# A change to a kernel

A Trainium2 kernel in Tile for eight cores. Each change is traced through the code before it is run; then its result is given, and at the end why.

## The inputs

From the reference program:

~~~python
D_MODEL = 1024
BATCH = 1
SEQ = 512
DEPTH = 2
N_META = 16
N_EVEN = (DEPTH + 1) // 2
N_ODD = DEPTH // 2
S5_WIDTH = D_MODEL // 2
S5_GROUP = 16
S5_GROUPS = S5_WIDTH // S5_GROUP
S5_STATE = 64
S5_DT_MIN = 0.001
S5_DT_MAX = 0.1
SB_HEAD_DIM = 64
SB_WIDTH = D_MODEL // 2
SB_HEADS = SB_WIDTH // SB_HEAD_DIM
SB_BLOCK = 128
HG_WIDTH = D_MODEL
HG_DK = 128
HG_HEADS = HG_WIDTH // HG_DK
HG_DV = HG_WIDTH // HG_HEADS
HG_CHUNK = 64
D_FF = 4 * D_MODEL
IN_AB = S5_WIDTH + 3 * SB_WIDTH
IN_C = 4 * HG_WIDTH
ALPHA = (2.0 * DEPTH) ** 0.25
BETA = (8.0 * DEPTH) ** -0.25
LN_EPS = 1e-5
RMS_EPS = 1e-6
kernel_name = 'hybrid_s5_stickbreak_hgrn2_deepnorm_meta'
~~~

The reference program's inputs, by name, type and shape, before any split over the cores:

~~~text
x: bfloat16 [1, 512, 1024]
meta: bfloat16 [16, 1024]
w_in_ab: bfloat16 [1, 1024, 2048]
s5_lam_re: bfloat16 [1, 32, 64]
s5_lam_im: bfloat16 [1, 32, 64]
s5_log_dt: bfloat16 [1, 32]
s5_b_re: bfloat16 [1, 32, 64, 16]
s5_b_im: bfloat16 [1, 32, 64, 16]
s5_c_re: bfloat16 [1, 32, 16, 64]
s5_c_im: bfloat16 [1, 32, 16, 64]
s5_d: bfloat16 [1, 32, 16]
s5_w_glu: bfloat16 [1, 512, 512]
s5_b_glu: bfloat16 [1, 512]
w_out_ab: bfloat16 [1, 1024, 1024]
w_in_c: bfloat16 [1, 1024, 4096]
hgrn_gamma: bfloat16 [2, 1024]
hgrn_norm_g: bfloat16 [1, 1024]
w_out_c: bfloat16 [1, 1024, 1024]
ln_mix_g: bfloat16 [2, 1024]
ln_mix_b: bfloat16 [2, 1024]
mlp_w_up: bfloat16 [2, 1024, 4096]
mlp_b_up: bfloat16 [2, 4096]
mlp_w_down: bfloat16 [2, 4096, 1024]
mlp_b_down: bfloat16 [2, 1024]
ln_mlp_g: bfloat16 [2, 1024]
ln_mlp_b: bfloat16 [2, 1024]
~~~

## The kernel

This version passes the check below. Parts that the changes do not touch are left out, as marked.

~~~python
from types import SimpleNamespace
import math
from concourse import mybir
import concourse.bass as bass
F32 = mybir.dt.float32
BF = mybir.dt.bfloat16
AF = mybir.ActivationFunctionType
ALU = mybir.AluOpType
A8 = ("core_a", "core_b", "hbm")
GROUPS = [list(range(8))]
class InOrder:
    def __init__(self, tc, eng):
        self.tc, self.eng, self.on, self.last = tc, eng, False, None
    def __getattr__(self, name):
        f = getattr(self.eng, name)
        if not callable(f) or name == "preload_act_table_set":
            return f
        def call(*args, **kw):
            if self.on and self.last is not None:
                with self.tc.issue_after(self.last.ins):
                    op = f(*args, **kw)
            else:
                op = f(*args, **kw)
            if hasattr(op, "ins"):
                self.last = op
            return op
        return call
ALPHA = (2.0 * 2) ** 0.25
TWO_PI = 2.0 * math.pi
MAGIC = 1.5 * 2.0 ** 23
# ... lines 31 to 48 left out
def kernel(tc, ins, outs):
    nc = tc.nc
    V, S, P, T = InOrder(tc, nc.vector), InOrder(tc, nc.scalar), nc.gpsimd, InOrder(tc, nc.tensor)
    out = outs[0]
    ctx = []
    def enter(cm):
        ctx.append(cm)
        return cm.__enter__()
    sb = enter(tc.sbuf_pool(name="sb", bufs=1))
    pp = enter(tc.psum_pool(name="pp", bufs=8))
    def t(name, shape, dt=F32, tag=None, bufs=1):
        if tag:
            return sb.tile(shape, dt, name=name, tag=tag, bufs=bufs)
        return sb.tile(shape, dt, name=name)
    def ps(shape, dt=F32):
        return pp.tile(shape, dt, name="ps", tag="ps")
    def bc(ap, shape, axis):
        return ap.unsqueeze(axis).to_broadcast(shape)
    NT = (34, 32)
# ... lines 68 to 75 left out
    fin = [hB[a][:, 0:2048].rearrange("p (r f) -> p r f", r=8) for a in range(2)]
    sA = [t(f"sA{l}", [128, 8, 2 * NT[0]] if l == 0 else [128, 8, 64], BF) for l in range(2)]
    def hview(tile_, nt):
        return tile_[:, 0:64 * nt].rearrange("p (r k j) -> p r k j", r=8, k=8)
# ... lines 80 to 83 left out
    def gather(dst, src, pat="R p f -> S p R f"):
        sem = sems.pop()
        inc = cc.remote_dma_broadcast_einops(dst, src, remote_sem=sem, repeat=pat)
        cc.wait_inc(sem, inc, acquire=[dst])
    def exchange(dst, src, pat="R p S f -> S p R f"):
        sem = sems.pop()
        inc = cc.remote_dma_broadcast_einops(dst, src, remote_sem=sem, rearrange=pat)
        cc.wait_inc(sem, inc, acquire=[dst])
# ... lines 92 to 94 left out
    S.dma_start(out=x_own[64:66, :], in_=ins["meta"][:, :])
# ... lines 96 to 99 left out
    def load_ab(n, i):
        return nc.sync.dma_start(out=wab[:, :, n], in_=wab_in[:, :, i, bass.ds(pid * 64, 64)])
# ... lines 102 to 104 left out
    S.dma_start(out=prow[0:4, 0:64], in_=ins["s5_lam_re"][0])
    S.dma_start(out=prow[4:8, 0:64], in_=ins["s5_lam_im"][0])
    ldt = t("ldt", [128, 4], BF)
    S.dma_start(out=ldt[:], in_=ins["s5_log_dt"][0:1, :].to_broadcast([128, 4]))
# ... lines 109 to 121 left out
    loads = []
    small = [False]
    sync_dep = mybir.DependencyInfo(mybir.DependencyClass.Sync, mybir.DependencyReason.DATA)
    def queued(d):
        if len(loads) >= (3 if small[0] else 2):
            tc.add_manual_dep(d.ins, loads[-3 if small[0] else -2].ins.name, sync_dep, reason="bounded weight queue")
        loads.append(d)
    def load_rows(dst, src, n, step):
        for k in range(0, n, step):
            queued(nc.sync.dma_start(out=dst[:, k:k + step], in_=src.rearrange("(k p) f -> p k f", p=128)[:, k:k + step]))
# ... lines 132 to 134 left out
    P.affine_select(out=ident[:], in_=ones[:], pattern=[[-1, 128]], compare_op=ALU.is_equal,
                    fill=0.0, base=0, channel_multiplier=1)
    NJ = 17
# ... lines 138 to 149 left out
    P.affine_select(out=negL[:], in_=negones[:], pattern=[[-1, 128]], compare_op=ALU.is_ge,
                    fill=0.0, base=0, channel_multiplier=1)
# ... lines 152 to 154 left out
    P.affine_select(out=negm[:], in_=zer[:], pattern=[[1, 128]], compare_op=ALU.is_gt,
                    fill=-1e30, base=0, channel_multiplier=-1)
    causal = t("causal", [128, 128], BF)
    P.affine_select(out=causal[:], in_=ones[:], pattern=[[1, 128]], compare_op=ALU.is_ge,
                    fill=0.0, base=0, channel_multiplier=-1)
    eps_ln = t("eps_ln", [128, 1])
    V.memset(eps_ln[:], 1e-5)
    one_c = t("one_c", [128, 1])
    V.memset(one_c[:], 1.0)
    eps_rms = t("eps_rms", [128, 1])
    V.memset(eps_rms[:], 1e-6)
# ... lines 166 to 177 left out
        V.tensor_scalar(out=hb0[0][:, 4 * kh:4 * kh + 4, 32:34], in0=p0[:, :, 64:66], scalar1=ALPHA, scalar2=None,
                        op0=ALU.mult)
    warm = t("warm", [128, 512], BF)
    V.memset(warm[:], 0.0)
    def keep_warm(n, cols=512):
        w_ps = ps([128, cols])
        for _ in range(n):
            w_last = T.matmul(w_ps[:], lhsT=ident[:], rhs=warm[:, 0:cols], start=True, stop=True)
        return w_last
# ... lines 187 to 208 left out
    G = t("G", [128, 4, 15, 16], BF)
# ... lines 210 to 213 left out
        P.tensor_scalar(out=hb0[a][:, :, 0:32].rearrange("p (h k) j -> p h k j", h=2),
                        in0=hv[:, :, bass.ds(pb, 1), 0:128].rearrange("p h b (k j) -> p h (b k) j", j=32),
                        scalar1=ALPHA, scalar2=None, op0=ALU.mult)
# ... lines 217 to 233 left out
    NV = at
# ... lines 235 to 256 left out
    dt = t("dt", [128, 4])
    S.activation(out=dt[:], in_=ldt[:], func=AF.Exp)
    ea = t("ea", [128, NJ, 4])
    av = t("av", [128, 4])
    V.tensor_tensor(out=av[:], in0=lre, in1=dt[:], op=ALU.mult)
    qv = t("qv", [128, 4])
    V.tensor_tensor(out=qv[:], in0=lim, in1=dt[:], op=ALU.mult)
    V.tensor_scalar(out=qv[:], in0=qv[:], scalar1=1.0 / TWO_PI, scalar2=None, op0=ALU.mult)
    sh = [128, NJ, 4]
    V.tensor_tensor(out=ea[:], in0=bc(jj[:], sh, 2), in1=bc(av[:], sh, 1), op=ALU.mult)
    S.activation(out=ea[:], in_=ea[:], func=AF.Exp)
    th = t("th", [128, 4])
    S.activation(out=th[:], in_=av[:], func=AF.Tanh, scale=0.5)
    r8 = t("r8", [128, 4, 66], tag="X1", bufs=16)
    V.tensor_copy(r8[:], bc(ea[:, 8, :], [128, 4, 66], 2))
    V.memset(r8[:, :, 0:1], 0.0)
    def frac(dst, src, shape, nm):
        rnd = t("rnd_" + nm, shape, tag="X2", bufs=5)
        V.tensor_scalar(out=rnd[:], in0=src, scalar1=MAGIC, scalar2=MAGIC, op0=ALU.add, op1=ALU.subtract)
        return V.tensor_tensor(out=dst, in0=src, in1=rnd[:], op=ALU.subtract)
    tr = t("tr", [128, 35, 4])
    V.tensor_tensor(out=tr[:, 0:NJ], in0=bc(jj[:], sh, 2), in1=bc(qv[:], sh, 1), op=ALU.mult)
    V.tensor_scalar(out=tr[:, NJ:2 * NJ], in0=tr[:, 0:NJ], scalar1=0.25, scalar2=None, op0=ALU.add)
    V.tensor_scalar(out=tr[:, 34], in0=qv[:], scalar1=0.5, scalar2=None, op0=ALU.mult)
    frac(tr[:], tr[:], [128, 35, 4], "j")
    sc_ = t("sc_", [128, 35, 4])
    S.activation(out=sc_[:], in_=tr[:], func=AF.Sin, scale=TWO_PI)
    rt = t("rt", [128, 2, 4, 66], tag="X2", bufs=5)
    V.tensor_tensor(out=rt[:, 0], in0=bc(tr[:, 8], [128, 4, 66], 2), in1=bc(cidx[:], [128, 4, 66], 1), op=ALU.mult)
    V.tensor_scalar(out=rt[:, 1], in0=rt[:, 0], scalar1=0.25, scalar2=None, op0=ALU.add)
    rt_op = frac(rt[:], rt[:], [128, 2, 4, 66], "c")
    rot = t("rot", [128, 2, 4, 66], tag="X2", bufs=5)
    rot_act = S.activation(out=rot[:], in_=rt[:], func=AF.Sin, scale=TWO_PI)
    sinT, cosT = rot[:, 0], rot[:, 1]
    def vt(nm, a, b, op):
        o = t(nm, [128, 4])
        V.tensor_tensor(out=o[:], in0=a, in1=b, op=op)
        return o[:]
    omt = t("omt", [128, 4])
    V.tensor_scalar(out=omt[:], in0=th[:], scalar1=-0.5, scalar2=0.5, op0=ALU.mult, op1=ALU.add)
# ... lines 297 to 302 left out
    V.scalar_tensor_tensor(out=nre[:], in0=n2, scalar=-2.0, in1=n1, op0=ALU.mult, op1=ALU.add)
# ... lines 304 to 320 left out
    V.tensor_tensor(out=pc[:], in0=ea[:], in1=sc_[:, NJ:2 * NJ], op=ALU.mult)
# ... lines 322 to 324 left out
    def xin(k):
        return hv[:, k // 4, :, 32 * (k % 4):32 * (k % 4) + 32]
    def min_(k):
        return hv[:, k // 4, :, 128 + k % 4]
# ... lines 329 to 335 left out
    def project(p):
        for hf in range(2):
# ... lines 338 to 342 left out
            if p == 0:
                with tc.issue_after(rot_act.ins):
                    S.activation(out=qT[:, cs], in_=j_ps[0:64, :], func=AF.Copy, scale=0.125)
                    k_acts.append(S.copy(kT[:, cs], j_ps[64:128, :]))
            else:
                with tc.issue_after(cim_op.ins):
                    V.tensor_copy(uT[:, cs], j_ps[0:64, :])
# ... lines 350 to 353 left out
        if p == 0:
          with tc.issue_after(cim_op.ins):
            V.tensor_scalar(out=qT[:, 0:16], in0=m_ps[0][0:64, :], scalar1=0.125, scalar2=None, op0=ALU.mult)
            V.tensor_copy(kT[:, 0:16], m_ps[0][64:128, :])
        else:
            with tc.issue_after(cim_op.ins):
                V.tensor_copy(uT[:, 0:16], m_ps[1][0:64, :])
                uv_dve.append(V.tensor_copy(vT[64:128, 0:16], m_ps[1][64:128, :]))
        return last
    qk_last = project(0)
# ... lines 364 to 370 left out
        V.tensor_scalar(out=cr2[:, 0, 64:128], in0=crow[:, 64:128], scalar1=-1.0, scalar2=None, op0=ALU.mult)
        V.tensor_scalar(out=cr2[:, 1, 0:64], in0=crow[:, 64:128], scalar1=-1.0, scalar2=None, op0=ALU.mult)
        V.tensor_scalar(out=cr2[:, 1, 64:128], in0=crow[:, 0:64], scalar1=-1.0, scalar2=None, op0=ALU.mult)
# ... lines 374 to 383 left out
        V.tensor_scalar(out=bsw[0:64], in0=bst[64:128], scalar1=-1.0, scalar2=None, op0=ALU.mult)
# ... lines 385 to 397 left out
    V.tensor_tensor(out=bbs[:], in0=bst[:], in1=bc(cre, sh3, 2), op=ALU.mult)
    V.tensor_tensor(out=tmp[:], in0=bsw[:], in1=bc(cim, sh3, 2), op=ALU.mult)
    V.tensor_tensor(out=bbs[:], in0=bbs[:], in1=tmp[:], op=ALU.add)
    V.tensor_tensor(out=bbw[:], in0=bsw[:], in1=bc(cre, sh3, 2), op=ALU.mult)
    tmp2 = t("tmpb2", sh3)
    V.tensor_tensor(out=tmp2[:], in0=bst[:], in1=bc(cim, sh3, 2), op=ALU.mult)
    V.tensor_tensor(out=bbw[:], in0=bbw[:], in1=tmp2[:], op=ALU.subtract)
# ... lines 405 to 408 left out
    def score(kt):
        T.matmul(zreg[kt], lhsT=kT[:, 16 + 128 * kt:144 + 128 * kt], rhs=qT[:, 16 + 128 * kt:528], start=(kt != 3), stop=False,
                 skip_group_check=True)
        T.matmul(zreg[kt][:, 0:128], lhsT=ident[:], rhs=negm[:], start=False, stop=True, skip_group_check=True)
    with tc.issue_after(cd_last.ins):
        score(1)
        score(3)
        score(2)
        T.matmul(zreg["mm"], lhsT=kT[:, 0:16], rhs=qT[:, 0:16], start=False, stop=False, skip_group_check=True)
        T.matmul(zreg["mm"], lhsT=ident[0:16, 0:16], rhs=negm[0:16, 0:16], start=False, stop=True, skip_group_check=True)
        score(0)
        z_last = T.matmul(zreg["mx"], lhsT=kT[:, 0:16], rhs=qT[:, 16:528], start=True, stop=True, skip_group_check=True)
# ... lines 421 to 426 left out
    def banks(fn):
        fn(wt[1][:], sp[1][:], zb[1][:])
        fn(wreg[2], spreg[2], zreg[2])
        fn(wt[0][:], sp[0][:], zb[0][:])
        fn(wreg["mx"], spreg["mx"], zreg["mx"])
        fn(wreg["mm"], spreg["mm"], zreg["mm"])
    sps = []
    banks(lambda w, s, z: sps.append(S.activation(out=s, in_=z, func=AF.Softplus)))
    with tc.issue_after(sps[-1].ins):
        S.preload_act_table_set("natural_log_exp_and_others")
    big = [128, 4, 8, 16]
    def per_group(ap):
        return ap.unsqueeze(2).to_broadcast(big)
    def per_power(ap):
        return ap.rearrange("p j g -> p g j").unsqueeze(3).to_broadcast(big)
# ... lines 442 to 445 left out
    V.tensor_tensor(out=ga[:], in0=per_group(bbs[:]), in1=per_power(pc[:, 9:17]), op=ALU.mult)
    V.tensor_tensor(out=gb[:], in0=per_group(bbw[:]), in1=per_power(psn[:, 9:17]), op=ALU.mult)
# ... lines 448 to 452 left out
    P.tensor_tensor(out=fa[0][:], in0=per_group(cf[:, 0]), in1=per_power(pc[:, 1:9]), op=ALU.mult)
    P.tensor_tensor(out=fa[1][:], in0=per_group(cf[:, 1]), in1=per_power(psn[:, 1:9]), op=ALU.mult)
    P.tensor_tensor(out=F1[:], in0=fa[0][:], in1=fa[1][:], op=ALU.add)
    P.tensor_tensor(out=fa[2][:], in0=per_group(cf[:, 1]), in1=per_power(pc[:, 1:9]), op=ALU.mult)
    P.tensor_tensor(out=fa[3][:], in0=per_group(cf[:, 0]), in1=per_power(psn[:, 1:9]), op=ALU.mult)
    P.tensor_tensor(out=F2[:], in0=fa[2][:], in1=fa[3][:], op=ALU.subtract)
# ... lines 459 to 474 left out
    V.tensor_scalar(out=xb[:, :, 1, 64:128], in0=g_ps[:, :, 0:64], scalar1=-1.0, scalar2=None, op0=ALU.mult)
# ... lines 476 to 505 left out
    V.tensor_tensor(out=r1[:], in0=X_ps[:], in1=cosT, op=ALU.mult)
    V.tensor_tensor(out=r2[:], in0=Xs_ps[:], in1=sinT, op=ALU.mult)
    V.tensor_tensor(out=r1[:], in0=r1[:], in1=r2[:], op=ALU.add)
    W = t("W", [128, 4, 66], tag="X1", bufs=16)
    V.tensor_tensor_scan(out=W[:].rearrange("p g c -> p (g c)"), data0=r8[:].rearrange("p g c -> p (g c)"),
                         data1=r1[:].rearrange("p g c -> p (g c)"), initial=0.0, op0=ALU.mult, op1=ALU.add)
    V.tensor_tensor(out=P1[:, :, 1:66], in0=W[:, :, 0:65], in1=cosT[:, :, 0:65], op=ALU.mult)
    p2_op = V.tensor_tensor(out=P2[:, :, 1:66], in0=W[:, :, 0:65], in1=sinT[:, :, 0:65], op=ALU.mult)
    def logw(kt):
        srcs = list(range(kt, 4))
        for n, k2 in enumerate(srcs):
            o0 = 128 * (k2 - kt)
            last = T.matmul(zreg[kt][:, o0:], lhsT=(negL if k2 == kt else negones)[:], rhs=spreg[k2], start=False,
                            stop=(n == len(srcs) - 1), skip_group_check=True)
        return last
    with tc.issue_after(X_last.ins):
        logw(3)
        logw(1)
        logw(2)
        T.matmul(zreg["mm"], lhsT=negL[0:16, 0:16], rhs=spreg["mm"], start=False, stop=True, skip_group_check=True)
        logw(0)
        for k2 in range(4):
            lw = T.matmul(zreg["mx"][:, 128 * k2:], lhsT=negones[:, 0:16], rhs=spreg[k2], start=False, stop=False,
                          skip_group_check=True)
        lw = T.matmul(zreg["mx"], lhsT=negL[0:16, 0:16], rhs=spreg["mx"], start=False, stop=True, skip_group_check=True)
    toep = t("toep", [128, 4, 128], BF, tag="X1", bufs=16)
    with tc.issue_after(p2_op.ins):
# ... lines 533 to 536 left out
    with tc.issue_after(lw.ins):
     for g in range(4):
        T.matmul(yc_ps[:, g, :], lhsT=toep[:, g, :], rhs=uc[:, g, :], start=True, stop=False)
        T.matmul(yc_ps[:, g, :], lhsT=F1[:, g], rhs=P1[:, g, :], start=False, stop=False)
        yc_last = T.matmul(yc_ps[:, g, :], lhsT=F2[:, g], rhs=P2[:, g, :], start=False, stop=True)
    def col(nm, l, n=8):
        return vc[:, row[nm] + l * n: row[nm] + (l + 1) * n]
    def fold(w, n, gname, bname, l, nm, first=8, E=V):
        f_ps = ps([128, n])
        bb = row[bname] + 8 * l
        for m in range(n):
            for k in range(8):
                f_last = T.matmul(f_ps[:, m:m + 1], lhsT=w(k)[:, 128 * m:128 * m + 128], rhs=vcb[:, bb + k:bb + k + 1],
                         start=(k == 0), stop=(k == 7))
        o = t("fb_" + nm, [128, n])
        o_op = V.tensor_copy(o[:], f_ps[:])
        gg = row[gname] + 8 * l
        def scale(ks, op):
            for k in ks:
                with (tc.issue_after(op.ins) if E is V else tc.issue_after(o_op.ins)):
                    op = E.tensor_scalar(out=w(k), in0=w(k), scalar1=vc[:, gg + k:gg + k + 1], scalar2=None, op0=ALU.mult)
            return op
        scale(range(first), o_op)
        return o, f_last, lambda op: scale(range(first, 8), op)
    bup = []
    def fold_up(l, first=8, E=V):
        o, f_last, s_last = fold(lambda k: wup[l][:, k, :], 4, "ln_mix_g", "ln_mix_b", l, f"up{l}", first, E)
        V.tensor_tensor(out=o[:], in0=o[:], in1=col("mlp_b_up", l, 4), op=ALU.add)
        bup.append(o)
        return f_last, s_last
    with tc.issue_after(yc_last.ins), tc.issue_after(tp_op.ins):
        f_last, scale_rest = fold_up(0, 3)
    exps = []
    banks(lambda w, s, z: exps.append(S.activation(out=w, in_=z, func=AF.Exp)))
    o_ps = ps([64, 512])
    om_ps = ps([64, 16])
    with tc.issue_after(f_last.ins):
        T.matmul(om_ps[:], lhsT=vm[:], rhs=wreg["mm"], start=True, stop=True)
        for kt in range(4):
            T.matmul(o_ps[:, 128 * kt:], lhsT=vs[:, kt, :], rhs=wreg[kt], start=(kt == 0), stop=False,
                     skip_group_check=True)
        o_last = T.matmul(o_ps[:], lhsT=vm[:], rhs=wreg["mx"], start=False, stop=True, skip_group_check=True)
    ob = t("ob", [64, 8, 66], BF, tag="X1", bufs=16)
    ov_ = o_ps[:].rearrange("p (a r j) -> p a r j", a=2, j=32)
# ... lines 581 to 587 left out
        S.activation(out=yc[:], in_=yc_ps[:], func=AF.Gelu_apprx_tanh)
# ... lines 589 to 604 left out
    def proj_start(w, rhs, ks, nt, hb):
        xs = []
        for hh in range(2):
            x_ps = ps([128, 4, nt])
            T.matmul(x_ps[:], lhsT=ident[:], rhs=hb[:, 4 * hh:4 * hh + 4], start=True, stop=False, skip_group_check=True)
            xs.append(x_ps)
        last = proj_add(xs, w, rhs, ks, False)
        return xs, last
    def proj_add(xs, w, rhs, ks, stop=True):
        for hh in range(2):
            for mm in range(4):
                m = 4 * hh + mm
                for k in ks:
                    last = T.matmul(xs[hh][:, mm, :], lhsT=w[:, k, 128 * m:128 * m + 128], rhs=rhs(k), start=False,
                                    stop=(stop and k == ks[-1]), skip_group_check=True)
        return last
    JS = [slice(0, 34), slice(34, 66)]
    gl_ps = ps([128, 4, 66])
    with tc.issue_after(y_last.ins):
        for m in range(4):
            b_last = T.matmul(gl_ps[:, m, :], lhsT=bglu[:, 128 * m:128 * m + 128], rhs=ones[0:1, 0:66],
                              start=(m == 0), stop=False, skip_group_check=True)
    with tc.issue_after(scale_rest(yb_last).ins):
        oR_op = V.tensor_copy(oR[64:128, 0:8:2, :], oR[0:64, 1:8:2, :])
    with tc.issue_after(oR_op.ins):
        V.tensor_copy(yR[64:128, 0:8:2, :], yR[0:64, 1:8:2, :])
    T.on = True
    keep_warm(4)
    x0 = []
    for a in range(2):
        x0.append(proj_start(wout, lambda k: oR[:, 2 * (k - 4), JS[a]], range(4, 8), NT[a], hb0[a][:])[0])
        if a == 0:
            for m in range(4):
                for k in range(4):
                    T.matmul(gl_ps[:, m, :], lhsT=wglu[:, k, 128 * m:128 * m + 128], rhs=yR[:, 2 * k, :],
                             start=False, stop=(k == 3), skip_group_check=True)
    def col_sums(l):
        c_ps = ps([128, 4])
        for m in range(4):
            for k in range(8):
                T.matmul(c_ps[:, m:m + 1], lhsT=wup[l][:, k, 128 * m:128 * m + 128], rhs=negones[:, 0:1],
                         start=(k == 0), stop=(k == 7))
        c_ = t("csum", [128, 4], tag="csum", bufs=2)
        S.copy(c_[:], c_ps[:])
        return c_
    cs0 = col_sums(0)
    yh = t("yh", [128, 4, 66], tag="X1", bufs=16)
    V.tensor_scalar(out=yh[:], in0=yR[:, 0:8:2, :], scalar1=0.5, scalar2=None, op0=ALU.mult)
    gt = t("gt", [128, 4, 66], tag="X1", bufs=16)
    glu_act = S.activation(out=gt[:], in_=gl_ps[:], func=AF.Tanh, scale=0.5)
    ao = t("ao", [128, 4, 66], BF)
    ao_op = V.scalar_tensor_tensor(out=ao[:], in0=gt[:], scalar=1.0, in1=yh[:], op0=ALU.add, op1=ALU.mult)
    with tc.issue_after(glu_act.ins):
        S.preload_act_table_set("natural_log_exp_and_others")
    with tc.issue_after(ao_op.ins):
        rg, rb = {}, {}
        for nm, l in (("ln_mix", 0), ("ln_mlp", 0), ("ln_mix", 1)):
            g_ = t(f"rg_{nm}{l}", [128, 8])
            V.tensor_scalar(out=g_[:], in0=col(nm + "_g", l), scalar1=ALPHA, scalar2=None, op0=ALU.mult)
            b_ = t(f"rb_{nm}{l}", [128, 8])
            if nm == "ln_mix":
                V.scalar_tensor_tensor(out=b_[:], in0=col("ln_mix_b", l), scalar=ALPHA, in1=col("mlp_b_down", l),
                                       op0=ALU.mult, op1=ALU.add)
            else:
                V.tensor_scalar(out=b_[:], in0=col("ln_mlp_b", l), scalar1=ALPHA, scalar2=None, op0=ALU.mult)
            rg[nm, l], rb[nm, l] = g_, b_
    def norm(xs, nt, send):
        return norm_b(xs, norm_a(xs, nt)[0], nt, send)
    def norm_a(xs, nt):
        st = t("nst", [128, 2, 8, nt], BF, tag="nst", bufs=2)
        V.tensor_copy(st[:, 0, 0:4], xs[0][:])
        v_op = V.tensor_tensor(out=st[:, 1, 0:4], in0=st[:, 0, 0:4], in1=st[:, 0, 0:4], op=ALU.mult)
        S.copy(st[:, 0, 4:8], xs[1][:])
        s_op = S.activation(out=st[:, 1, 4:8], in_=xs[1][:], func=AF.Square)
        return st, v_op, s_op
    def norm_b(xs, st, nt, send, stats=None):
# ... lines 681 to 687 left out
        V.tensor_tensor(out=msq[:], in0=mean[:], in1=mean[:], op=ALU.mult)
        var = t("var", [128, nt], tag="nvar", bufs=2)
        var_op = V.tensor_tensor(out=var[:], in0=s_ps[:, 1], in1=msq[:], op=ALU.subtract)
        rstd = t("rstd", [128, nt], tag="nrstd", bufs=2)
        S.activation(out=rstd[:], in_=var[:], func=AF.Ln, bias=eps_ln[:])
        n_act.append(S.activation(out=rstd[:], in_=rstd[:], func=AF.Exp, scale=-0.5))
        if stats is not None:
            s2 = t("s2", [128, 2, nt], BF, tag="s2", bufs=2)
# ... lines 696 to 704 left out
        n_op = V.tensor_tensor(out=send, in0=d[:], in1=bc(rstd[:], shp, 1), op=ALU.mult)
        n_dve.append(n_op)
        return last
    def norm_steps(xs, st, nt, send, stats=None):
        shp = [128, 8, nt]
        s_ps = ps([128, 2, nt])
        mean = t("mean", [128, nt], tag="nmean", bufs=2)
        msq = t("msq", [128, nt], tag="nmsq", bufs=2)
        var = t("var", [128, nt], tag="nvar", bufs=2)
        rstd = t("rstd", [128, nt], tag="nrstd", bufs=2)
        d = t("d", shp, tag="nd", bufs=2)
        s2 = t("s2", [128, 2, nt], BF, tag="s2", bufs=2) if stats is not None else None
        def mean_():
            for k in range(8):
                T.matmul(s_ps[:], lhsT=onesd[:], rhs=st[:, :, k, :], start=(k == 0), stop=(k == 7))
            V.tensor_copy(mean[:], s_ps[:, 0])
        def var_():
            V.tensor_tensor(out=msq[:], in0=mean[:], in1=mean[:], op=ALU.mult)
            V.tensor_tensor(out=var[:], in0=s_ps[:, 1], in1=msq[:], op=ALU.subtract)
            if s2 is not None:
                V.tensor_copy(s2[:, 0], mean[:])
        def rstd_():
            S.activation(out=rstd[:], in_=var[:], func=AF.Ln, bias=eps_ln[:])
            n_act.append(S.activation(out=rstd[:], in_=rstd[:], func=AF.Exp, scale=-0.5))
        def stats_():
            V.tensor_copy(s2[:, 1], rstd[:])
            gather(stats[:], s2[:].rearrange("p s j -> p (s j)"))
        def d_():
            for hh in range(2):
                V.tensor_tensor(out=d[:, 4 * hh:4 * hh + 4], in0=xs[hh][:], in1=bc(mean[:], [128, 4, nt], 1),
                                op=ALU.subtract)
        def n_():
            n_dve.append(V.tensor_tensor(out=send, in0=d[:], in1=bc(rstd[:], shp, 1), op=ALU.mult))
        return mean_, var_, rstd_, stats_, d_, n_
    n_dve = []
    n_act = []
    def residual(send, hbn, key, n):
        rs = [128, 8, n]
        r_ = t("r_", rs, tag="nr", bufs=2)
        P.tensor_tensor(out=r_[:], in0=send[:, :, 0:n], in1=bc(rg[key][:], rs, 2), op=ALU.mult)
        P.tensor_tensor(out=hbn, in0=r_[:], in1=bc(rb[key][:], rs, 2), op=ALU.add)
    def mlp_up(l, a, nt, hook=None):
        w = 8 * nt
        hT = hview(hA[a], nt)
        hid = t(f"hid{a}", [128, 4, w], BF, tag=f"hid{a}", bufs=1)
        for m in range(4):
            if hook and m == 3:
                hook()
            up = ps([128, w])
            for k in range(8):
                last = T.matmul(up[:], lhsT=wup[l][:, k, 128 * m:128 * m + 128], rhs=hT[:, :, k, :],
                                start=(k == 0), stop=(k == 7))
            rl = sb.tile([128, w], F32, name=f"rl{l}", tag="rl", bufs=3)
            S.activation(out=rl[:], in_=up[:], func=AF.Relu, bias=bup[l][:, m:m + 1])
            V.tensor_tensor(out=hid[:, m, :], in0=rl[:], in1=rl[:], op=ALU.mult)
        return hid, last
    def mlp_up_raw(l, nt, cs, hooks=()):
        w = 8 * nt
        hT = hview(hA[0], nt)
        hid = t("hid0", [128, 4, w], BF, tag="hid0", bufs=1)
        mean_, rstd_ = sA[l][:, :, 0:nt], sA[l][:, :, nt:2 * nt]
        for m in range(4):
            up = ps([128, w])
            for k in range(8):
                last = T.matmul(up[:], lhsT=wup[l][:, k, 128 * m:128 * m + 128], rhs=hT[:, :, k, :], start=(k == 0),
                                stop=(k == 7))
            if m < len(hooks):
                hooks[m]()
            z = t(f"z{l}", [128, w], tag="rl", bufs=3)
            zr = z[:].rearrange("p (r j) -> p r j", j=nt)
            V.scalar_tensor_tensor(out=zr, in0=mean_, scalar=cs[:, m:m + 1],
                                   in1=up[:].rearrange("p (r j) -> p r j", j=nt), op0=ALU.mult, op1=ALU.add)
            V.tensor_tensor(out=zr, in0=zr, in1=rstd_, op=ALU.mult)
            rl = t(f"rl{l}", [128, w], tag="rl", bufs=3)
            S.activation(out=rl[:], in_=z[:], func=AF.Relu, bias=bup[l][:, m:m + 1])
            V.tensor_tensor(out=hid[:, m, :], in0=rl[:], in1=rl[:], op=ALU.mult)
        return hid, last
    def mlp_down(l, a, nt, hid, hook=None, hm=0):
        w = 8 * nt
        part = t(f"part{a}", [128, 8, 8, nt], BF, tag=f"part{a}", bufs=1)
        for m in range(8):
            dn = ps([128, w])
            for f in range(4):
                last = T.matmul(dn[:], lhsT=wdn[l][:, f, 128 * m:128 * m + 128], rhs=hid[:, f, :],
                                start=(f == 0), stop=(f == 3))
            if hook and m == hm:
                hook()
            dst = part[:, :, m, :]
            (S.copy if m % 2 else V.tensor_copy)(dst, dn[:].rearrange("p (r j) -> p r j", j=nt))
        exchange(rcv[a][:, 0:64 * nt].rearrange("p (r f) -> p r f", r=8), part[:].rearrange("p r m j -> p r (m j)"))
        return last
    s_mm = []
    def summed(a, nt, hb):
        xs = []
        rc = rcv[a][:, 0:64 * nt].rearrange("p (r k j) -> p r k j", r=8, k=8)
        for hh in range(2):
            x_ps = ps([128, 4, nt])
            hs = slice(4 * hh, 4 * hh + 4)
            T.matmul(x_ps[:], lhsT=ident[:], rhs=hb[:, hs], start=True, stop=False, skip_group_check=True)
            for r in range(8):
                s_mm.append(T.matmul(x_ps[:], lhsT=ident[:], rhs=rc[:, r, hs], start=False, stop=(r == 7),
                                     skip_group_check=True))
            xs.append(x_ps)
        return xs
    def out_proj(w, rhs, nt, hb):
        return proj_start(w, rhs, range(8), nt, hb)[0]
    hb1 = [t(f"hb1{a}", [128, 8, NT[a]], BF) for a in range(2)]
    hb2 = [t(f"hb2{a}", [128, 8, 32], BF) for a in range(2)]
    hb3 = [t(f"hb3{a}", [128, 8, 32], BF) for a in range(2)]
    def agather(dst, s, nt):
        gather(dst[:, 0:64 * nt].rearrange("p (r f) -> p r f", r=8), s.rearrange("p k j -> p (k j)"))
    def mix_norm(l, a, x_ps, nt, s):
        st, _, _ = norm_a(x_ps, nt)
        if a == 0:
            agather(hA[0], st[:, 0], nt)
            return norm_b(x_ps, st, nt, s[:], sA[l])
        last = norm_b(x_ps, st, nt, s[:])
        agather(hA[a], s[:], nt)
        return last
    def mix0(a):
        nt = NT[a]
        x_ps = x0[a]
        proj_add(x_ps, wout, lambda k: ao[:, k, JS[a]], range(4))
        s = t("send", [128, 8, nt], BF, tag=f"nsend{a}", bufs=2)
        last = mix_norm(0, a, x_ps, nt, s)
        residual(s, hb1[a][:], ("ln_mix", 0), nt)
        return last
    def ffn0(a, x_ps=None, st=None):
        nt = NT[a]
        if x_ps is None:
            x_ps = summed(a, nt, hb1[a][:])
            st = norm_a(x_ps, nt)[0]
        s = t("send", [128, 8, nt], BF, tag=f"nsend{a}", bufs=2)
        last = norm_b(x_ps, st, nt, s[:])
        agather(hB[a], s[:], nt)
        residual(s, hb2[a][:], ("ln_mlp", 0), 32)
        return last
    def mix1(a):
        x_ps = out_proj(woc, lambda k: mR[a][:, k, :], 32, hb2[a][:])
        s = t("send", [128, 8, 32], BF, tag=f"nsend{a}", bufs=2)
        last = mix_norm(1, a, x_ps, 32, s)
        residual(s, hb3[a][:], ("ln_mix", 1), 32)
        return last
    def hgrn_consts():
        g0 = vc[:, row["gamma"]:row["gamma"] + 1]
        g1 = vc[:, row["gamma"] + 1:row["gamma"] + 2]
        gm = t("gm", [128, 2])
        gmax = t("gmax", [128, 1])
        with tc.issue_after(n_dve[-1].ins):
            V.tensor_tensor(out=gmax[:], in0=g0, in1=g1, op=ALU.max)
        V.tensor_scalar(out=gm[:], in0=vc[:, row["gamma"]:row["gamma"] + 2], scalar1=gmax[:], scalar2=None,
                        op0=ALU.subtract)
        ge = t("ge", [128, 2])
        with tc.issue_after(glu_act.ins):
            S.activation(out=ge[:], in_=gm[:], func=AF.Exp)
        gs_ = t("gs_", [128, 1])
        V.tensor_tensor(out=gs_[:], in0=ge[:, 0:1], in1=ge[:, 1:2], op=ALU.add)
        gr = t("gr", [128, 1])
        V.reciprocal(gr[:], gs_[:])
        lb = t("lb", [128, 3])
        V.tensor_tensor(out=lb[:, 0:2], in0=ge[:], in1=bc(gr[:, 0], [128, 2], 1), op=ALU.mult)
        V.tensor_scalar(out=lb[:, 2:3], in0=lb[:, 0:1], scalar1=-1.0, scalar2=None, op0=ALU.mult)
        return lb
    states = []
    def hgrn(a):
        nt = NT[a]
        lo = 0 if a == 0 else 16
        rf, rg_ = slice(lo, 272), slice(272, 528)
        c2 = [128, 2, 128]
        nu = 2 if a == 0 else 1
        hT = hview(hB[a], nt)
        h = {}
        def main_(x):
            return x.rearrange("p (r j) -> p r j", j=32)
        def meta_(x):
            return x.rearrange("p (r n) -> p r n", n=2)
        def proj(i, ks=range(8)):
            n = nt if i in (1, 2) else 32
            if 0 in ks:
                h[i] = ps([128, 8, n])
            for k in ks:
                T.matmul(h[i][:], lhsT=wc[:, k, i, :], rhs=hT[:, :, k, 0:n], start=(k == 0), stop=(k == 7))
        def f_in():
            h["fg"] = fg = t("fg", [128, 528], tag="X2", bufs=5)
            V.tensor_scalar(out=main_(fg[:, 16:272]), in0=h[1][:, :, 0:32],
                            scalar1=bwc[:, 1:2], scalar2=-80.0, op0=ALU.add, op1=ALU.max)
            if a == 0:
                V.tensor_scalar(out=meta_(fg[:, 0:16]), in0=h[1][:, :, 32:34],
                                scalar1=bwc[:, 1:2], scalar2=-80.0, op0=ALU.add, op1=ALU.max)
        def g_in():
            V.tensor_scalar(out=main_(h["fg"][:, 272:528]), in0=h[3][:],
                            scalar1=bwc[:, 3:4], scalar2=-80.0, op0=ALU.add, op1=ALU.max)
        def f_log():
            fg = h["fg"]
            h["ln2"] = ln2 = t("ln2", [128, 272], tag="X1", bufs=16)
            S.activation(out=fg[:, rf], in_=fg[:, rf], func=AF.Exp, scale=-1.0)
            S.activation(out=ln2[:, lo:], in_=fg[:, rf], func=AF.Ln, scale=lb[:, 1:2], bias=one_c[:])
            S.activation(out=fg[:, rf], in_=fg[:, rf], func=AF.Ln, bias=one_c[:])
        def scan():
            h["b"] = b = t("b", [128, 272], tag="X1", bufs=16)
            if a == 1:
                P.memset(b[:, 15:16], 0.0)
            V.tensor_tensor_scan(out=b[:, lo:], data0=h["ln2"][:, lo:], data1=h["fg"][:, rf], initial=0.0,
                                 op0=ALU.add, op1=ALU.subtract)
        def sig():
            S.activation(out=h["fg"][:, rf], in_=h["fg"][:, rf], func=AF.Exp, scale=-1.0)
        def k_in():
            h["kk"] = kk = t("kk", [128, 272], tag="X1", bufs=16)
            V.tensor_scalar(out=kk[:, lo:], in0=h["fg"][:, lo:272], scalar1=lb[:, 2:3], scalar2=lb[:, 0:1],
                            op0=ALU.mult, op1=ALU.add)
        def ends():
            b = h["b"]
            return b[:, 15:144:128], b[:, 79:208:128], b[:, 143:272:128]
        def dist():
            h["d1"] = d1 = t("d1", c2, tag="X1", bufs=16)
            V.tensor_tensor(out=d1[:], in0=h["b"][:, 16:272].rearrange("p (c s) -> p c s", s=128),
                            in1=bc(ends()[1], c2, 2), op=ALU.subtract)
            bs_, bm_, be_ = ends()
            h["e123"] = e123 = t("e123", [128, 3, 2], tag="e123", bufs=2)
            P.tensor_tensor(out=e123[:, 0], in0=bm_, in1=bs_, op=ALU.subtract)
            P.tensor_tensor(out=e123[:, 1], in0=be_, in1=bm_, op=ALU.subtract)
            P.tensor_tensor(out=e123[:, 2], in0=be_, in1=bs_, op=ALU.subtract)
        def ek():
            h["ek"] = t("ek", c2, tag="X1", bufs=16)
            S.activation(out=h["ek"][:], in_=h["d1"][:], func=AF.Exp, scale=-1.0)
        def eq():
            h["eq"] = t("eq", c2, tag="X1", bufs=16)
            S.activation(out=h["eq"][:], in_=h["d1"][:], func=AF.Exp)
        def ex():
            h["ex"] = t("ex", [128, 3, 2], tag="ex", bufs=2)
            S.activation(out=h["ex"][:], in_=h["e123"][:], func=AF.Exp)
        def i_in():
            h["isq"] = isq = t("isq", [128, 272], BF, tag="isq", bufs=2)
            V.tensor_scalar(out=main_(isq[:, 16:272]), in0=h[2][:, :, 0:32],
                            scalar1=bwc[:, 2:3], scalar2=None, op0=ALU.add)
            if a == 0:
                V.tensor_scalar(out=meta_(isq[:, 0:16]), in0=h[2][:, :, 32:34],
                                scalar1=bwc[:, 2:3], scalar2=None, op0=ALU.add)
        def k_dec():
            h["kd"] = kd = t("kd", c2, BF, tag="kd", bufs=2)
            V.tensor_tensor(out=kd[:], in0=h["kk"][:, 16:272].rearrange("p (c s) -> p c s", s=128), in1=h["ek"][:],
                            op=ALU.mult)
        def q_dec():
            h["qd"] = qd = t("qd", c2, BF, tag="qd", bufs=2)
            V.scalar_tensor_tensor(out=qd[:].rearrange("p c (r j) -> p (c r) j", j=32), in0=h[0][:],
                                   scalar=bwc[:, 0:1], in1=h["eq"][:].rearrange("p c (r j) -> p (c r) j", j=32),
                                   op0=ALU.add, op1=ALU.mult)
        def i_tr():
            h["iv_ps"] = iv_ps = ps([128, 3, 128], BF)
            for c in range(2):
                T.transpose(iv_ps[:, c, :], h["isq"][:, 16 + 128 * c:144 + 128 * c], ident[:])
            if a == 0:
                T.transpose(iv_ps[0:16, 2, :], h["isq"][:, 0:16], ident[:])
        def i_out():
            h["iv"] = iv = t("iv", c2, BF, tag="iv", bufs=2)
            V.tensor_copy(iv[:], h["iv_ps"][:, 0:2])
            if a == 0:
                h["im"] = t("im", [16, 128], BF)
                V.tensor_copy(h["im"][:], h["iv_ps"][0:16, 2])
        def m_exp():
            h["ekm"] = t("ekm", [128, 16])
            S.activation(out=h["ekm"][:], in_=h["b"][:, 0:16], func=AF.Exp, scale=-1.0, bias=h["b"][:, 15:16])
        def m_dec():
            h["kdm"] = t("kdm", [128, 16], BF)
            V.tensor_tensor(out=h["kdm"][:], in0=h["kk"][:, 0:16], in1=h["ekm"][:], op=ALU.mult)
        def k_tr():
            h["kt_ps"] = kt_ps = ps([128, 3, 128], BF)
            if a == 0:
                T.transpose(kt_ps[0:16, 2, :], h["kdm"][:], ident[:])
            for c in range(nu):
                T.transpose(kt_ps[:, c, :], h["kd"][:, c, :], ident[:])
        def k_out():
            kt_ps = h["kt_ps"]
            if a == 0:
                h["kmt"] = t("kmt", [16, 128], BF)
                S.copy(h["kmt"][:], kt_ps[0:16, 2, :])
            h["kdt"] = t("kdt", c2, BF, tag="kdt", bufs=2)
            S.copy(h["kdt"][:, 0:nu], kt_ps[:, 0:nu, :])
        def upd():
            h["U"] = U_ps = ps([128, 3, 128])
            if a == 0:
                T.matmul(U_ps[:, 2, :], lhsT=h["kmt"][:], rhs=h["im"][:], start=True, stop=True)
            for c in range(nu):
                T.matmul(U_ps[:, c, :], lhsT=h["kdt"][:, c, :], rhs=h["iv"][:, c, :], start=True, stop=True)
        def st0():
            s0 = t("st0", [128, 128])
            V.tensor_copy(s0[:], h["U"][:, 2])
            states.append(s0)
        def step(c):
            tu = t("tu", [128, 128], tag="tu", bufs=2)
            S.activation(out=tu[:], in_=h["U"][:, c], func=AF.Copy, scale=h["ex"][:, 1, c:c + 1])
            st_ = t(f"st{2 * a + c + 1}", [128, 128])
            V.scalar_tensor_tensor(out=st_[:], in0=states[-1][:], scalar=h["ex"][:, 2, c:c + 1], in1=tu[:],
                                   op0=ALU.mult, op1=ALU.add)
            states.append(st_)
        def s_out(c):
            if c == 0:
                h["Sb"] = t("Sb", c2, BF, tag="Sb", bufs=2)
            S.activation(out=h["Sb"][:, c], in_=states[2 * a + c][:], func=AF.Copy, scale=h["ex"][:, 0, c:c + 1])
        def score():
            h["s_ps"] = s_ps = ps(c2)
            kd, qd = h["kd"], h["qd"]
            for c in range(2):
                T.matmul(s_ps[0:64, c, :], lhsT=kd[:, c, 0:64], rhs=qd[:, c, :], start=True, stop=True)
                T.matmul(s_ps[64:128, c, 64:128], lhsT=kd[:, c, 64:128], rhs=qd[:, c, 64:128], start=True, stop=True)
        def mask():
            s_ps = h["s_ps"]
            h["sc"] = sc = t(f"sc{a}", c2, BF)
            P.memset(sc[64:128, :, 0:64], 0.0)
            V.tensor_tensor(out=sc[0:64], in0=s_ps[0:64], in1=bc(causal[0:64, :], [64, 2, 128], 1), op=ALU.mult)
            V.tensor_tensor(out=sc[64:128, :, 64:128], in0=s_ps[64:128, :, 64:128],
                            in1=bc(causal[64:128, 64:128], [64, 2, 64], 1), op=ALU.mult)
        def g_sig():
            fg = h["fg"]
            S.activation(out=fg[:, rg_], in_=fg[:, rg_], func=AF.Exp, scale=-1.0)
            S.activation(out=fg[:, rg_], in_=fg[:, rg_], func=AF.Ln, bias=one_c[:])
            S.activation(out=fg[:, rg_], in_=fg[:, rg_], func=AF.Exp, scale=-1.0)
        def g_out():
            h["gs"] = gs = t("gs", [128, 8, 32], BF, tag="gs", bufs=2)
            V.scalar_tensor_tensor(out=gs[:], in0=h[3][:], scalar=bwc[:, 3:4],
                                   in1=main_(h["fg"][:, 272:528]), op0=ALU.add, op1=ALU.mult)
        def oh():
            h["oh"] = oh_ps = ps(c2)
            for c in range(2):
                T.matmul(oh_ps[:, c, :], lhsT=h["iv"][:, c, :], rhs=h["sc"][:, c, :], start=True, stop=False)
                T.matmul(oh_ps[:, c, :], lhsT=h["Sb"][:, c, :], rhs=h["qd"][:, c, :], start=False, stop=True)
            h["osq"] = t("osq", c2, BF, tag="osq", bufs=2)
            S.activation(out=h["osq"][:], in_=oh_ps[:], func=AF.Square)
        def ms():
            h["ms"] = ps([128, 256])
            T.matmul(h["ms"][:], lhsT=ones128[:], rhs=h["osq"][:], start=True, stop=True)
        def rr():
            h["rr"] = t("rr", [128, 256], tag="X1", bufs=16)
            S.activation(out=h["rr"][:], in_=h["ms"][:], func=AF.Ln, bias=eps_rms[:])
            S.activation(out=h["rr"][:], in_=h["rr"][:], func=AF.Exp, scale=-0.5)
        def og():
            h["og"] = t("og", [128, 256], tag="X1", bufs=16)
            V.scalar_tensor_tensor(out=h["og"][:], in0=h["oh"][:].rearrange("p c s -> p (c s)"),
                                   scalar=vc[:, row["norm_g"]:row["norm_g"] + 1],
                                   in1=h["gs"][:].rearrange("p r j -> p (r j)"), op0=ALU.mult, op1=ALU.mult)
        def send():
            mb = t("mb", [128, 256], BF, tag="mb", bufs=2)
            V.tensor_tensor(out=mb[:], in0=h["og"][:], in1=h["rr"][:], op=ALU.mult)
            exchange(mR[a][:], main_(mb[:]))
        return SimpleNamespace(**{k: v for k, v in locals().items() if callable(v)})
    ov = out[0].rearrange("(a r p) (q d) -> a q p r d", a=2, p=32, q=4)
    def final_rows():
        gb_ps = ps([128, 2, 256])
        for q in range(4):
            for n in range(2):
                T.matmul(gb_ps[32 * q:32 * q + 32, n], lhsT=ones[0:1, 0:32], rhs=gbrow[:, n, 256 * q:256 * q + 256],
                         start=(n == 0), stop=(n == 1), skip_group_check=True)
        gb = t("gb_rows", [128, 2, 256], tag="X2", bufs=5)
        V.tensor_copy(gb[:], gb_ps[:])
        sel = t("sel", [128, 4, 32])
        for q in range(4):
            qs = slice(32 * q, 32 * q + 32)
            V.tensor_scalar(out=sel[qs], in0=bc(ident[qs, qs], [32, 4, 32], 1), scalar1=1.0 / 1024, scalar2=None,
                            op0=ALU.mult)
        return gb, sel[:].rearrange("p q j -> p (q j)")
    def final(a):
        xs = summed(a, 32, hb3[a][:])
        st = t("nst", [128, 8, 32], BF, tag="nst", bufs=2)
        V.tensor_copy(st[:, 0:4], xs[0][:])
        S.copy(st[:, 4:8], xs[1][:])
        f_ps = ps([128, 256])
        for q in range(4):
            for k in range(2 * q, 2 * q + 2):
                T.matmul(f_ps[32 * q:32 * q + 32, 128 * (k % 2):128 * (k % 2) + 128], lhsT=st[:, k, :], rhs=ident[:],
                         start=(k % 2 == 0), stop=(k % 2 == 1), skip_group_check=True)
        jk = t("jk", [128, 256], BF, tag="jk", bufs=2)
        sm = t("sm", [128, 2], tag="sm", bufs=2)
        S.activation(out=jk[:], in_=f_ps[:], func=AF.Copy, accum_out=sm[:, 0:1])
        S.activation(out=jk[:], in_=f_ps[:], func=AF.Square, accum_out=sm[:, 1:2])
        m_ps = ps([128, 2])
        T.matmul(m_ps[:], lhsT=sel, rhs=sm[:], start=True, stop=True)
        mv = t("mv", [128, 4], tag="mv", bufs=2)
        V.tensor_copy(mv[:, 0:2], m_ps[:])
        nv_op = V.scalar_tensor_tensor(out=mv[:, 2:3], in0=mv[:, 0:1], scalar=mv[:, 0:1], in1=mv[:, 1:2], op0=ALU.mult,
                                       op1=ALU.subtract)
        rs = t("rs", [128, 1], tag="rs", bufs=2)
        S.activation(out=rs[:], in_=mv[:, 2:3], func=AF.Ln, scale=-1.0, bias=eps_ln[:])
        S.activation(out=rs[:], in_=rs[:], func=AF.Exp, scale=-0.5)
        xg = t("xg", [128, 256], tag="X1", bufs=16)
        with after(nv_op):
            V.scalar_tensor_tensor(out=xg[:], in0=f_ps[:], scalar=mv[:, 0:1], in1=gb[:, 0], op0=ALU.subtract, op1=ALU.mult)
        fs = t("fs", [128, 256], BF, tag="fs", bufs=2)
        V.scalar_tensor_tensor(out=fs[:], in0=xg[:], scalar=rs[:], in1=gb[:, 1], op0=ALU.mult, op1=ALU.add)
        for h in range(2):
            gather(fin[a][64 * h:64 * h + 64], fs[64 * h:64 * h + 64])
            for q in range(2 * h, 2 * h + 2):
                nc.sync.dma_start(out=ov[a, q], in_=fin[a][32 * q:32 * q + 32])
    def after(m):
        return tc.issue_after(m.ins)
    mix0(0)
    mix0(1)
    lb = hgrn_consts()
    hid, _ = mlp_up_raw(0, 34, cs0)
    bwc, _, _ = fold(lambda k: wc[:, k].rearrange("p t c -> p (t c)"), 4, "ln_mlp_g", "ln_mlp_b", 0, "c")
    mlp_down(0, 0, 34, hid)
    fold_up(1)
    n0 = []
    def sum0():
        n0.append(summed(0, 34, hb1[0][:]))
        n0.append(norm_a(n0[0], 34)[0])
    hid, _ = mlp_up(0, 1, 32, sum0)
    mlp_down(0, 1, 32, hid, lambda: ffn0(0, *n0))
    A, B = hgrn(0), hgrn(1)
    V.on = S.on = True
    A.proj(1)
    A.proj(2)
    x1 = summed(1, 32, hb1[1][:])
    A.proj(0)
    A.f_in()
    A.f_log()
    A.i_in()
    st1, _, _ = norm_a(x1, 32)
    s1 = t("send", [128, 8, 32], BF, tag="nsend1", bufs=2)
    mean_, var_, rstd_, _, d_, n_ = norm_steps(x1, st1, 32, s1[:])
    A.scan()
    A.sig()
    A.i_tr()
    mean_()
    A.dist()
    A.proj(3)
    var_()
    A.m_exp()
    A.ek()
    rstd_()
    A.eq()
    A.ex()
    A.k_in()
    A.m_dec()
    A.k_dec()
    A.k_tr()
    d_()
    n_()
    agather(hB[1], s1[:], 32)
    A.i_out()
    A.q_dec()
    A.k_out()
    A.g_in()
    A.upd()
    A.st0()
    A.step(0)
    A.score()
    A.step(1)
    A.s_out(0)
    A.s_out(1)
    A.mask()
    A.g_sig()
    A.oh()
    B.proj(1, range(4))
    A.ms()
    B.proj(1, range(4, 8))
    A.g_out()
    A.og()
    A.rr()
    A.send()
    residual(s1, hb2[1][:], ("ln_mlp", 0), 32)
    B.proj(2)
    cs1 = col_sums(1)
    B.f_in()
    B.f_log()
    B.i_in()
    x_ps = out_proj(woc, lambda k: mR[0][:, k, :], 32, hb2[0][:])
    B.scan()
    st0_, _, _ = norm_a(x_ps, 32)
    agather(hA[0], st0_[:, 0], 32)
    B.sig()
    B.proj(0)
    s0 = t("send", [128, 8, 32], BF, tag="nsend0", bufs=2)
    mean_, var_, rstd_, stats_, d_, n_ = norm_steps(x_ps, st0_, 32, s0[:], sA[1])
    mean_()
    B.dist()
    B.i_tr()
    var_()
    B.ek()
    rstd_()
    stats_()
    B.proj(3)
    B.eq()
    B.ex()
    B.k_in()
    B.k_dec()
    B.k_tr()
    B.i_out()
    B.q_dec()
    B.k_out()
    d_()
    B.upd()
    B.score()
    B.step(0)
    B.s_out(0)
    B.s_out(1)
    B.g_in()
    B.mask()
    B.g_sig()
    B.g_out()
    n_()
    residual(s0, hb3[0][:], ("ln_mix", 1), 32)
    def mid0():
        B.oh()
    def mid1():
        B.ms()
        B.rr()
        B.og()
        B.send()
    hid, u10 = mlp_up_raw(1, 32, cs1, (mid0, mid1))
    V.on = S.on = False
    mix1(1)
    d10 = mlp_down(1, 0, 32, hid)
    with after(n_dve[-1]):
        gb, sel = final_rows()
    hid, u11 = mlp_up(1, 1, 32)
    d11 = mlp_down(1, 1, 32, hid)
    final(0)
    final(1)
    for cm in reversed(ctx):
        cm.__exit__(None, None, None)
~~~

## The check

Each version is built for the chip and then run in the instruction-level simulator with its race detector on. The run must end, and the outputs must be finite and agree with the reference within bounds. A version can fail by a data race, a semaphore race, a deadlock, NaN or inf, wrong values, a read of memory that it has not written, or a refusal by the build. The simulator fills memory that was never written with NaN and refuses most reads of bytes that still belong to an earlier tile. Tile gives a tile its slot at its first write; tiles of one tag take their slots in the order in which the code first writes them, while other ready work may be reordered; a deadlock over slots is found when the kernel is built.

## Change 1, to the kernel above

~~~diff
--- before.py
+++ after.py
@@ -763,6 +763,12 @@
         hT = hview(hA[0], nt)
         hid = t("hid0", [128, 4, w], BF, tag="hid0", bufs=1)
         mean_, rstd_ = sA[l][:, :, 0:nt], sA[l][:, :, nt:2 * nt]
+        rls = []
+        def square(m):
+            if m % 2:
+                S.activation(out=hid[:, m, :], in_=rls[m][:], func=AF.Square)
+            else:
+                V.tensor_tensor(out=hid[:, m, :], in0=rls[m][:], in1=rls[m][:], op=ALU.mult)
         for m in range(4):
             up = ps([128, w])
             for k in range(8):
@@ -775,9 +781,11 @@
             V.scalar_tensor_tensor(out=zr, in0=mean_, scalar=cs[:, m:m + 1],
                                    in1=up[:].rearrange("p (r j) -> p r j", j=nt), op0=ALU.mult, op1=ALU.add)
             V.tensor_tensor(out=zr, in0=zr, in1=rstd_, op=ALU.mult)
-            rl = t(f"rl{l}", [128, w], tag="rl", bufs=3)
-            S.activation(out=rl[:], in_=z[:], func=AF.Relu, bias=bup[l][:, m:m + 1])
-            V.tensor_tensor(out=hid[:, m, :], in0=rl[:], in1=rl[:], op=ALU.mult)
+            S.activation(out=z[:], in_=z[:], func=AF.Relu, bias=bup[l][:, m:m + 1])
+            rls.append(z)
+            if m:
+                square(m - 1)
+        square(3)
         return hid, last
     def mlp_down(l, a, nt, hid, hook=None, hm=0):
         w = 8 * nt
@@ -892,7 +900,7 @@
                 V.tensor_scalar(out=meta_(fg[:, 0:16]), in0=h[1][:, :, 32:34],
                                 scalar1=bwc[:, 1:2], scalar2=-80.0, op0=ALU.add, op1=ALU.max)
         def g_in():
-            V.tensor_scalar(out=main_(h["fg"][:, 272:528]), in0=h[3][:],
+            P.tensor_scalar(out=main_(h["fg"][:, 272:528]), in0=h[3][:],
                             scalar1=bwc[:, 3:4], scalar2=-80.0, op0=ALU.add, op1=ALU.max)
         def f_log():
             fg = h["fg"]
@@ -1014,11 +1022,10 @@
             V.tensor_tensor(out=sc[0:64], in0=s_ps[0:64], in1=bc(causal[0:64, :], [64, 2, 128], 1), op=ALU.mult)
             V.tensor_tensor(out=sc[64:128, :, 64:128], in0=s_ps[64:128, :, 64:128],
                             in1=bc(causal[64:128, 64:128], [64, 2, 64], 1), op=ALU.mult)
-        def g_sig():
-            fg = h["fg"]
-            S.activation(out=fg[:, rg_], in_=fg[:, rg_], func=AF.Exp, scale=-1.0)
-            S.activation(out=fg[:, rg_], in_=fg[:, rg_], func=AF.Ln, bias=one_c[:])
-            S.activation(out=fg[:, rg_], in_=fg[:, rg_], func=AF.Exp, scale=-1.0)
+        def g_exp():
+            S.activation(out=h["fg"][:, rg_], in_=h["fg"][:, rg_], func=AF.Exp, scale=-1.0)
+        def g_ln():
+            S.activation(out=h["fg"][:, rg_], in_=h["fg"][:, rg_], func=AF.Ln, bias=one_c[:])
         def g_out():
             h["gs"] = gs = t("gs", [128, 8, 32], BF, tag="gs", bufs=2)
             V.scalar_tensor_tensor(out=gs[:], in0=h[3][:], scalar=bwc[:, 3:4],
@@ -1099,8 +1106,10 @@
     mix0(0)
     mix0(1)
     lb = hgrn_consts()
+    V.on = S.on = True
     hid, _ = mlp_up_raw(0, 34, cs0)
     bwc, _, _ = fold(lambda k: wc[:, k].rearrange("p t c -> p (t c)"), 4, "ln_mlp_g", "ln_mlp_b", 0, "c")
+    V.on = S.on = False
     mlp_down(0, 0, 34, hid)
     fold_up(1)
     n0 = []
@@ -1121,74 +1130,78 @@
     st1, _, _ = norm_a(x1, 32)
     s1 = t("send", [128, 8, 32], BF, tag="nsend1", bufs=2)
     mean_, var_, rstd_, _, d_, n_ = norm_steps(x1, st1, 32, s1[:])
+    A.i_tr()
     A.scan()
+    A.dist()
+    A.proj(0, range(5))
     A.sig()
-    A.i_tr()
     mean_()
-    A.dist()
+    A.proj(0, range(5, 8))
     A.proj(3)
+    A.g_in()
+    A.m_exp()
+    A.k_in()
+    A.ek()
     var_()
-    A.m_exp()
-    A.ek()
+    A.m_dec()
     rstd_()
+    A.k_dec()
+    A.k_tr()
+    A.i_out()
     A.eq()
     A.ex()
-    A.k_in()
-    A.m_dec()
-    A.k_dec()
-    A.k_tr()
+    A.k_out()
     d_()
     n_()
     agather(hB[1], s1[:], 32)
-    A.i_out()
+    A.upd()
+    A.g_exp()
+    A.st0()
     A.q_dec()
-    A.k_out()
-    A.g_in()
-    A.upd()
-    A.st0()
     A.step(0)
     A.score()
     A.step(1)
     A.s_out(0)
     A.s_out(1)
+    A.g_ln()
     A.mask()
-    A.g_sig()
+    A.g_exp()
+    A.g_out()
     A.oh()
-    B.proj(1, range(4))
     A.ms()
-    B.proj(1, range(4, 8))
-    A.g_out()
     A.og()
     A.rr()
     A.send()
     residual(s1, hb2[1][:], ("ln_mlp", 0), 32)
+    B.proj(1)
     B.proj(2)
     cs1 = col_sums(1)
     B.f_in()
     B.f_log()
     B.i_in()
     x_ps = out_proj(woc, lambda k: mR[0][:, k, :], 32, hb2[0][:])
+    B.i_tr()
     B.scan()
+    B.dist()
     st0_, _, _ = norm_a(x_ps, 32)
     agather(hA[0], st0_[:, 0], 32)
     B.sig()
-    B.proj(0)
     s0 = t("send", [128, 8, 32], BF, tag="nsend0", bufs=2)
     mean_, var_, rstd_, stats_, d_, n_ = norm_steps(x_ps, st0_, 32, s0[:], sA[1])
+    B.ek()
     mean_()
-    B.dist()
-    B.i_tr()
+    B.proj(0)
+    B.k_in()
     var_()
-    B.ek()
+    B.k_dec()
     rstd_()
+    B.k_tr()
+    B.eq()
+    B.ex()
+    B.i_out()
     stats_()
     B.proj(3)
-    B.eq()
-    B.ex()
-    B.k_in()
-    B.k_dec()
-    B.k_tr()
-    B.i_out()
+    B.g_in()
     B.q_dec()
     B.k_out()
     d_()
@@ -1197,18 +1210,19 @@
     B.step(0)
     B.s_out(0)
     B.s_out(1)
-    B.g_in()
+    B.g_exp()
     B.mask()
-    B.g_sig()
+    B.g_ln()
+    B.g_exp()
     B.g_out()
     n_()
     residual(s0, hb3[0][:], ("ln_mix", 1), 32)
     def mid0():
         B.oh()
+        B.ms()
     def mid1():
-        B.ms()
+        B.og()
         B.rr()
-        B.og()
         B.send()
     hid, u10 = mlp_up_raw(1, 32, cs1, (mid0, mid1))
     V.on = S.on = False
~~~

### Trace

1. The hunks, in order.
- `mlp_up_raw`: the `rl` tile is dropped. `Relu` is written in place on `z` (tag "rl", bufs=3), tiles are kept in `rls`, and `square(m)` runs one trip late, odd m on ScalarE as `Square`, even m on VectorE. Writes `hid[:, m, :]`.
- `g_in`: `V.tensor_scalar` becomes `P.tensor_scalar`, where `P` is `nc.gpsimd`; out `h["fg"][:, 272:528]`, in0 `h[3][:]`.
- `g_sig` is split into `g_exp` and `g_ln`, each reading and writing `fg[:, rg_]`.
- `V.on = S.on = True` surrounds the first `mlp_up_raw` and the `fold` of `wc`.
- The A and B call sequences are reordered; `A.proj(0)` gains a split `range(5)`, `range(5, 8)`.
- `mid0` takes `B.ms()`; `mid1` runs `og` before `rr`.

2. `mlp_up_raw`, slots. Tag "rl" has three slots. First writes come in order z0, z1, z2, z3. Trip 0 writes z0 and Relus it. Trip 1 writes z1, then `square(0)` reads z0. Trip 2 writes z2, then `square(1)`. Trip 3 writes z3, which needs the slot of z0, whose last reader `square(0)` was issued in trip 1. After the loop `square(3)` reads z3. At most two or three tiles live at once. Could the in-order chains with `V.on` form a cycle? V order is z0 ops, z1 ops, sq0, z2 ops, z3 ops, sq2. S order is relu0, relu1, relu2, sq1, relu3, sq3. The z3 write waits for sq0, earlier on V. The later `rl` tiles of `mlp_up` wait for sq1 to sq3, all issued earlier. No cycle here.

3. `mlp_up_raw`, values. `zr` is a view of `z`, so the in-place Relu keeps the same bytes. `rls[m]` is appended before `square(m)` is called: at m=1, `square(0)` indexes `rls[0]`; after the loop `square(3)` indexes `rls[3]`. All four `hid` columns are written before `mlp_down`. ScalarE's `Square` writing BF to SBUF is an ordinary form, already used for `osq`. Values hold.

4. `g_in`, the operand. Where does `h[3]` live? In `proj`: `if 0 in ks:` then `h[i] = ps([128, 8, n])`, and `ps` is `return pp.tile(shape, dt, name="ps", tag="ps")`, with `pp = enter(tc.psum_pool(name="pp", bufs=8))`. For i = 3, n is 32, so `h[3]` is a [128, 8, 32] fp32 PSUM tile of 1 KiB per partition, written by `T.matmul(h[i][:], ...)`. The changed line is `P.tensor_scalar(out=main_(h["fg"][:, 272:528]), in0=h[3][:], ...)`. Is `P` a wrapper that could choose another engine? The line `V, S, P, T = InOrder(tc, nc.vector), InOrder(tc, nc.scalar), nc.gpsimd, InOrder(tc, nc.tensor)` gives `P` as GpSimd itself, not the engine-agnostic form. The PSUM page of the Trainium skill states that GpSimd cannot touch PSUM, having no PSUM read or write port, and that any GpSimd op with a PSUM operand fails the back end's verifier. Other printed `P` uses with comparable roles read SBUF, for example: `e123` reads `b`, `residual` reads `send`, `rg`, `rb`, and the `hb0` scaling reads `hv`. None settles the legality of a PSUM operand. `A.g_in()` is called unconditionally after `A.proj(3)`, and `B.g_in()` after `B.proj(3)`, so both instructions are emitted. This is an illegal operand on every schedule.

5. `g_exp`, `g_ln`. The old chain was Exp, Ln, Exp with scale -1, 1, -1. In A: `A.g_exp()` after `upd`, `A.g_ln()` after `s_out(1)`, `A.g_exp()` after `mask`, then `A.g_out()`. In B: `g_exp`, `mask`, `g_ln`, `g_exp`, `g_out`. Both give Exp(-x), Ln(1 + .), Exp(-.), which is the same sigmoid. `fg[:, 272:528]` is written by `g_in` earlier in each order. Does `f_log` or `sig` touch those columns? They use `rf`, ending at 272. Disjoint.

6. `V.on = S.on = True` near the first `mlp_up_raw`. With the flag on, each op is queued behind `self.last` on the same engine; `last` is tracked even while off, so the first added edge points to an earlier op, not a later one. The `fold` also uses `tc.issue_after(op.ins)` on earlier ops. Edges point backwards in trace order, so these edges alone add no cycle.

7. A sequence. `A.proj(0)` is already called whole before `A.f_in()`, and the hunk adds `A.proj(0, range(5))` and `A.proj(0, range(5, 8))`. Is the first call removed? The line `A.proj(0)` following `x1 = summed(1, 32, hb1[1][:])` lies between the hunk at `n0 = []` and the one starting at `st1, _, _ = norm_a(x1, 32)`. The header offsets settle whether something changed there: the preceding hunk is `@@ -1099,8 +1106,10 @@`, a running offset of +9 at its end, and the next is `@@ -1121,74 +1130,78 @@`, also +9. Nothing between them changed, so the early `A.proj(0)` stays.

8. Consequence of that duplicate. `A.proj(0, range(5))` contains 0, so `h[0] = ps([128, 8, n])` takes a fresh PSUM tile, and the first one has no reader; `q_dec` reads the second, complete after `range(5, 8)` with `stop=(k == 7)`. The result is the same product recomputed. The first tile is released after its writer matmuls, with no outside reader to wait for. Extra PSUM pressure is one allocation of eight. The values hold.

9. A data dependencies in the new order. `A.i_tr` follows `A.i_in` (isq) . `A.dist` follows `A.scan` (b). `A.m_exp` reads `b`. `A.k_in` reads `fg` after `A.sig`. `A.ek` reads `d1`. `A.m_dec` follows `k_in` and `m_exp`; `A.k_dec` follows `k_in` and `ek`; `k_tr` follows both. `A.q_dec` follows `A.eq` and `proj(0)`. `step` follows `ex`, `upd`, `st0`. `score` follows `q_dec`. `A.oh` reads `sc` and `Sb`, both set earlier. No missing key.

10. B order. `B.i_tr` follows `B.i_in`; `B.dist` follows `B.scan`; `B.ek` follows `B.dist`; `B.proj(0)` precedes `B.q_dec`; `B.proj(3)` precedes `B.g_in`. `B.proj(1)` is now one whole call ahead of `B.f_in`. In `mid0`, `oh` sets `osq` before `ms`; in `mid1`, `og` uses `oh` and `gs`, and `send` needs `og` and `rr`. The order is sound.

11. PSUM slots in the reordered part. With eight slots, the live set includes `iv_ps`, `h[0]`, `h[3]`, `x1`'s two tiles and `s_ps`: six, with `kt_ps` making seven before `i_out` and `d_` free theirs. The discarded `h[0]` is free after its matmuls, and `h[1]`, `h[2]` have been read by `f_in`, `i_in`. No shortage follows from the printed A lines.

12. Weighing. The PSUM operand of `P.tensor_scalar` in `g_in` is certain on every schedule and is met while the kernel is being built, before anything is simulated. The duplicate projection only costs work. The forecast is a refusal by the build, on a GpSimd instruction reading PSUM.

Verdict before the run: the build refuses it (chance of passing: 2 in 100).

### Result

The version was refused by the build.

~~~text
ValueError: I-1533 (InstTensorScalarPtr): ins[0], tensor 'ps_1524', is in PSUM, which the Pool engine (nc.gpsimd) cannot read or write, and the compiler refuses it. Issue this instruction on nc.vector or nc.scalar, or give it a tensor in SBUF
~~~

## Why change 1 failed

Another version passed the same check. Against the failing version:

~~~diff
--- before.py
+++ after.py
@@ -900,7 +900,7 @@
                 V.tensor_scalar(out=meta_(fg[:, 0:16]), in0=h[1][:, :, 32:34],
                                 scalar1=bwc[:, 1:2], scalar2=-80.0, op0=ALU.add, op1=ALU.max)
         def g_in():
-            P.tensor_scalar(out=main_(h["fg"][:, 272:528]), in0=h[3][:],
+            V.tensor_scalar(out=main_(h["fg"][:, 272:528]), in0=h[3][:],
                             scalar1=bwc[:, 3:4], scalar2=-80.0, op0=ALU.add, op1=ALU.max)
         def f_log():
             fg = h["fg"]
@@ -1138,7 +1138,6 @@
     mean_()
     A.proj(0, range(5, 8))
     A.proj(3)
-    A.g_in()
     A.m_exp()
     A.k_in()
     A.ek()
@@ -1154,6 +1153,7 @@
     d_()
     n_()
     agather(hB[1], s1[:], 32)
+    A.g_in()
     A.upd()
     A.g_exp()
     A.st0()
~~~

In `g_in`, the change turns `V.tensor_scalar` into `P.tensor_scalar` with `in0=h[3][:]`. The setup line binds `P` to `nc.gpsimd` directly, so no other engine can be chosen.

`h[3]` is made in `proj` by `h[i] = ps([128, 8, n])`. `ps` takes its tile from `pp`, which is `tc.psum_pool(name="pp", bufs=8)`. With n = 32 the tile holds 8 x 32 fp32 values, 1024 bytes per partition, in PSUM. The build therefore meets a Pool instruction whose first input is in PSUM. The message says so of `ins[0]`, tensor `ps_1524`, in I-1533. It does not say which of the two calls this is; likely `A.g_in()`, which is traced first.

The deciding rule comes from the message, and the Trainium skill's PSUM page agrees: GpSimd has no PSUM port, and an op with a PSUM operand fails the verifier. In the passing kernel `g_in` ran on `V`, which may read PSUM.

The repair's return to `V.tensor_scalar` keeps the PSUM operand but gives it to an engine that may read it, so it cures the fault rather than silencing the check. Moving `A.g_in()` after `agather(hB[1], s1[:], 32)` changes only its place in the order and would not have lifted the refusal.

On a chip. The build refuses this version, so no program exists and nothing reaches a chip.

The trace in hindsight. Step 4 decided it: it followed `h[3]` through `ps` to the PSUM pool and `P` to `nc.gpsimd`, and the message names that operand.

Step 11 is false in "with `kt_ps` making seven". The last read of `s_ps` is in `var_()`, which precedes `A.m_dec()` and `A.k_dec()` in VectorE's order, and the transposes of `A.k_tr()`, on TensorE, read what those two write. The set at `kt_ps` is `iv_ps`, `h[0]`, `h[3]`, two `x1` tiles and `kt_ps`: six.

The result settles only the operand. For the slot and order doubts, the passing version is the evidence: it keeps the split `g_exp` and `g_ln`, the in-place `Relu` and the repeated `A.proj(0)`. The trace named no second fault. No verdict rested on left-out lines.

To carry over. When a change moves an instruction to `nc.gpsimd`, trace every operand back to the pool that made its tile; an input straight from a matmul tile is in PSUM, which GpSimd cannot read or write.
